# Expert weight streaming: chunks loaded in pairs by one DMA, with the slot map, landing semaphores and transposed-operand column order changed to match

A Trainium2 kernel in raw Bass, reviewed for correctness before it was run.

## The reference

~~~python
import jax, jax.numpy as jnp
from jax import lax
import numpy as np
D_MODEL = 1024
BATCH = 1
SEQ = 512
DEPTH = 1
D_MIX = D_MODEL
D_HGRN = D_MIX // 2
HGRN_HEAD_DIM = 128
HGRN_HEADS = D_HGRN // HGRN_HEAD_DIM
HGRN_CHUNK = 64
D_ATTN = D_MIX - D_HGRN
ATTN_HEAD_DIM = 64
ATTN_HEADS = D_ATTN // ATTN_HEAD_DIM
DILATED_PATTERNS = ((128, 1), (512, 4), (2048, 16))
D_IN_PROJ = 4 * D_HGRN + 3 * D_ATTN
N_EXPERTS = 32
TOP_K = 4
D_EXPERT = D_MODEL
SWIGLU_ALPHA = 1.702
SWIGLU_LIMIT = 7.0
MOE_BLOCK = 128
NORM_EPS = 1e-6
kernel_name = 'hymba_hgrn2_dilated_moe_block'
def _rmsnorm(x, g):
    xf = x.astype(jnp.float32)
    r = lax.rsqrt(jnp.mean(xf * xf, axis=-1, keepdims=True) + NORM_EPS)
    return (xf * r).astype(x.dtype) * g
def _head_rmsnorm(o, g, n_heads):
    B, S, W = o.shape
    of = o.astype(jnp.float32).reshape(B, S, n_heads, W // n_heads)
    of = of * lax.rsqrt(jnp.mean(of * of, axis=-1, keepdims=True) + NORM_EPS)
    return of.reshape(B, S, W).astype(o.dtype) * g
def _hgrn2(q, f_logit, v, lb):
    B, S, H, K = q.shape
    C = HGRN_CHUNK
    NC = S // C
    f = lb + (1.0 - lb) * jax.nn.sigmoid(f_logit)
    log_f = jnp.log(f)
    k = 1.0 - f
    def to_chunks(t):
        return t.reshape(B, NC, C, H, t.shape[-1]).transpose(1, 0, 3, 2, 4)
    causal = jnp.tril(jnp.ones((C, C), dtype=bool))
    def step(state, inp):
        qc, kc, vc, gc = inp
        b = jnp.cumsum(gc, axis=2)
        o_inter = jnp.einsum('bhtk,bhkv->bhtv', qc * jnp.exp(b), state)
        diff = b[:, :, :, None, :] - b[:, :, None, :, :]
        decay = jnp.exp(jnp.where(causal[:, :, None], diff, -jnp.inf))
        scores = jnp.einsum('bhtk,bhsk,bhtsk->bhts', qc, kc, decay)
        o_intra = jnp.einsum('bhts,bhsv->bhtv', scores, vc)
        b_last = b[:, :, -1:, :]
        new_state = (jnp.exp(b_last[:, :, 0, :])[..., None] * state
                     + jnp.einsum('bhsk,bhsv->bhkv', kc * jnp.exp(b_last - b), vc))
        return new_state, o_inter + o_intra
    V = v.shape[-1]
    s0 = jnp.zeros((B, H, K, V), jnp.float32)
    _, o = lax.scan(step, s0, (to_chunks(q), to_chunks(k), to_chunks(v), to_chunks(log_f)))
    return o.transpose(1, 0, 3, 2, 4).reshape(B, S, H * V)
def _dilated_pattern(q, k, v, window, dil):
    B, S, H, Dh = q.shape
    blk = window // dil
    span = dil * blk
    L = -(-S // span) * span
    M = L // dil
    nb = M // blk
    def to_classes(t):
        t = jnp.pad(t, ((0, 0), (0, L - S), (0, 0), (0, 0)))
        return t.reshape(B, M, dil, H, Dh).transpose(0, 2, 1, 3, 4).reshape(B, dil, nb, blk, H, Dh)
    def with_prev(t):
        prev = jnp.pad(t, ((0, 0), (0, 0), (1, 0), (0, 0), (0, 0), (0, 0)))[:, :, :-1]
        return jnp.concatenate([prev, t], axis=3)
    qc = to_classes(q)
    kw = with_prev(to_classes(k))
    vw = with_prev(to_classes(v))
    s = jnp.einsum('brnqhd,brnkhd->brnhqk', qc, kw) * (Dh ** -0.5)
    qi = jnp.arange(blk)[:, None]
    ki = jnp.arange(2 * blk)[None, :]
    dist = qi + blk - ki
    band = (dist >= 0) & (dist <= blk)
    has_prev = (jnp.arange(nb) > 0)[:, None, None] | (ki >= blk)[None]
    mask = band[None] & has_prev
    s = jnp.where(mask[None, None, :, None], s, -jnp.inf)
    m = jnp.max(s, axis=-1, keepdims=True)
    p = jnp.exp(s - m)
    den = jnp.sum(p, axis=-1)
    den_q = jnp.transpose(den, (0, 1, 2, 4, 3))
    o = jnp.einsum('brnhqk,brnkhd->brnqhd', p, vw) / den_q[..., None]
    lse = jnp.transpose(m[..., 0], (0, 1, 2, 4, 3)) + jnp.log(den_q)
    def from_classes(t):
        t = t.reshape((B, dil, M) + t.shape[4:])
        t = jnp.moveaxis(t, 1, 2)
        return t.reshape((B, L) + t.shape[3:])[:, :S]
    return from_classes(o), from_classes(lse)
def _dilated_mixture(q, k, v):
    outs = []
    lses = []
    for window, dil in DILATED_PATTERNS:
        o_p, lse_p = _dilated_pattern(q, k, v, window, dil)
        outs.append(o_p)
        lses.append(lse_p)
    wts = jax.nn.softmax(jnp.stack(lses, axis=0), axis=0)
    return jnp.sum(jnp.stack(outs, axis=0) * wts[..., None], axis=0)
def _clamped_swiglu(u):
    glu = jnp.minimum(u[..., ::2], SWIGLU_LIMIT)
    lin = jnp.clip(u[..., 1::2], -SWIGLU_LIMIT, SWIGLU_LIMIT)
    return glu * jax.nn.sigmoid(SWIGLU_ALPHA * glu) * (lin + 1.0)
def _moe(h, router_w, router_b, w_up, b_up, w_down, b_down):
    N, D = h.shape
    NK = N * TOP_K
    logits = (h @ router_w + router_b).astype(jnp.float32)
    top_vals, top_idx = lax.top_k(logits, TOP_K)
    gates = jax.nn.softmax(top_vals, axis=-1)
    flat_e = top_idx.reshape(-1)
    flat_tok = jnp.arange(NK, dtype=jnp.int32) // TOP_K
    order = jnp.argsort(flat_e)
    sorted_e = flat_e[order]
    sorted_tok = flat_tok[order]
    counts = jnp.bincount(flat_e, length=N_EXPERTS)
    padded = (counts + MOE_BLOCK - 1) // MOE_BLOCK * MOE_BLOCK
    pad_end = jnp.cumsum(padded)
    pad_start = pad_end - padded
    start = jnp.cumsum(counts) - counts
    dest = pad_start[sorted_e] + jnp.arange(NK, dtype=jnp.int32) - start[sorted_e]
    R = NK + N_EXPERTS * MOE_BLOCK
    NB = R // MOE_BLOCK
    xbuf = jnp.zeros((R, D), h.dtype).at[dest].set(h[sorted_tok])
    block_e = jnp.clip(jnp.searchsorted(pad_end, jnp.arange(NB) * MOE_BLOCK, side='right'),
                       0, N_EXPERTS - 1)
    def expert_block(args):
        xb, e = args
        u = xb @ w_up[e] + b_up[e]
        return _clamped_swiglu(u) @ w_down[e] + b_down[e]
    ybuf = lax.map(expert_block, (xbuf.reshape(NB, MOE_BLOCK, D), block_e)).reshape(R, D)
    y = ybuf[dest] * gates.reshape(-1)[order][:, None].astype(ybuf.dtype)
    return jnp.zeros((N, D), h.dtype).at[sorted_tok].add(y)
def setup_inputs(seed: int = 0) -> dict:
    key = jax.random.key(seed)
    ks = jax.random.split(key, 16)
    f32 = jnp.float32
    nrm = lambda k, shape, scale: jax.random.normal(k, shape, f32) * scale
    return {
        'x': jax.random.normal(ks[0], (BATCH, SEQ, D_MODEL), f32),
        'norm1_g': 1.0 + nrm(ks[1], (DEPTH, D_MODEL), 0.02),
        'w_in': nrm(ks[2], (DEPTH, D_MODEL, D_IN_PROJ), D_MODEL ** -0.5),
        'hgrn_lb_logits': nrm(ks[3], (DEPTH + 1, D_HGRN), 0.5),
        'hgrn_norm_g': 1.0 + nrm(ks[4], (DEPTH, D_HGRN), 0.02),
        'attn_norm_g': 1.0 + nrm(ks[5], (DEPTH, D_ATTN), 0.02),
        'w_out': nrm(ks[6], (DEPTH, D_MIX, D_MODEL), D_MIX ** -0.5),
        'norm2_g': 1.0 + nrm(ks[7], (DEPTH, D_MODEL), 0.02),
        'router_w': nrm(ks[8], (DEPTH, D_MODEL, N_EXPERTS), D_MODEL ** -0.5),
        'router_b': nrm(ks[9], (DEPTH, N_EXPERTS), 0.01),
        'w_up': nrm(ks[10], (DEPTH, N_EXPERTS, D_MODEL, 2 * D_EXPERT), D_MODEL ** -0.5),
        'b_up': nrm(ks[11], (DEPTH, N_EXPERTS, 2 * D_EXPERT), 0.01),
        'w_down': nrm(ks[12], (DEPTH, N_EXPERTS, D_EXPERT, D_MODEL), D_EXPERT ** -0.5),
        'b_down': nrm(ks[13], (DEPTH, N_EXPERTS, D_MODEL), 0.01),
        'final_norm_g': 1.0 + nrm(ks[14], (D_MODEL,), 0.02),
    }
def reference(x, norm1_g, w_in, hgrn_lb_logits, hgrn_norm_g, attn_norm_g, w_out, norm2_g,
              router_w, router_b, w_up, b_up, w_down, b_down, final_norm_g):
    B, S, D = x.shape
    f32 = jnp.float32
    lb_all = jnp.cumsum(jax.nn.softmax(hgrn_lb_logits.astype(f32), axis=0), axis=0)
    splits = [D_HGRN, 2 * D_HGRN, 3 * D_HGRN, 4 * D_HGRN, 4 * D_HGRN + D_ATTN, 4 * D_HGRN + 2 * D_ATTN]
    for l in range(DEPTH):
        h = _rmsnorm(x, norm1_g[l])
        proj = h @ w_in[l]
        hq, hf, hi, hg, aq, ak, av = jnp.split(proj, splits, axis=-1)
        lb = lb_all[l].reshape(HGRN_HEADS, HGRN_HEAD_DIM)
        to_h = lambda t: t.astype(f32).reshape(B, S, HGRN_HEADS, HGRN_HEAD_DIM)
        o_a = _hgrn2(to_h(hq), to_h(hf), to_h(hi), lb).astype(x.dtype)
        o_a = _head_rmsnorm(o_a, hgrn_norm_g[l], HGRN_HEADS) * jax.nn.silu(hg)
        to_a = lambda t: t.astype(f32).reshape(B, S, ATTN_HEADS, ATTN_HEAD_DIM)
        o_b = _dilated_mixture(to_a(aq), to_a(ak), to_a(av)).reshape(B, S, D_ATTN).astype(x.dtype)
        o_b = _head_rmsnorm(o_b, attn_norm_g[l], ATTN_HEADS)
        x = x + jnp.concatenate([o_a, o_b], axis=-1) @ w_out[l]
        h2 = _rmsnorm(x, norm2_g[l]).reshape(B * S, D)
        x = x + _moe(h2, router_w[l], router_b[l], w_up[l], b_up[l], w_down[l], b_down[l]).reshape(B, S, D)
    return _rmsnorm(x, final_norm_g)
_drawn_inputs = setup_inputs
def setup_inputs(seed=0):
    import zlib
    import numpy as np
    out = dict(_drawn_inputs(seed))
    spreads = {}
    factors = {'hgrn_norm_g': 3.163, 'b_up': 8.0, 'b_down': 8.0, 'final_norm_g': 2.872}
    for name, (base, spread) in spreads.items():
        noise = np.random.default_rng([zlib.crc32(name.encode()), seed]).standard_normal(out[name].shape)
        drawn = base * np.exp(spread * noise) if base else spread * noise
        out[name] = __import__('jax').numpy.asarray(drawn.astype(out[name].dtype))
    for name, factor in factors.items():
        out[name] = (out[name] * factor).astype(out[name].dtype)
    return out
~~~

## The kernel before

This version passed the check below.

Parts that the change does not touch are left out, as marked.

~~~python
import math
from contextlib import ExitStack
import numpy as np
import concourse.bass as bass
from concourse import mybir
F32 = mybir.dt.float32
F32R = mybir.dt.float32r
I32 = mybir.dt.int32
ALU = mybir.AluOpType
ACT = mybir.ActivationFunctionType
AX = mybir.AxisListType
P = 128
SEQ = 512
TT = SEQ // P
D = 1024
DK = D // P
HALF = D // 2
HH = 4
AH = 8
DH = HALF // AH
CH = 32
NCH = SEQ // CH
NE = 32
TOPK = 4
NF = 2 * D
EPS = 1e-6
ALPHA = 1.702
LIMIT = 7.0
SILU_LIMIT = ALPHA * LIMIT / (1.0 + math.exp(-ALPHA * LIMIT))
PATTERNS = ((128, 1), (512, 4), (2048, 16))
MAXX = 16
NEG = -1e30
RAW = 12
SPL = 6
UPC = DK
DNC = DK // 2
NC = UPC + DNC
PH = P // 2
PAIRS = (NE - 4) // 2
SMALLS = (NE - 2) // 2
# ... lines 41 to 69 left out
def hybrid_moe_block(nc, x, norm1_g, w_in, lb_logits, hgrn_g, attn_g, w_out, norm2_g, router_w,
# ... lines 71 to 75 left out
    normed_dram = nc.dram_tensor("normed_rows", (SEQ + P, D), F32, kind="Internal").ap()
    acc_dram = nc.dram_tensor("residual_rows", (SEQ + P, D), F32, kind="Internal").ap()
    ctx = ExitStack()
    with ctx:
        sems = {}
        def S(name):
            if name not in sems:
                sems[name] = ctx.enter_context(nc.semaphore(name))
# ... lines 84 to 90 left out
        CW = max(b for _, b in where.values())
        C = at("shape_consts", [P, CW])
# ... lines 93 to 96 left out
        fm0 = top[0]
        bias_hl = at("bias_hl", [64, NF + D], F32R)
        pos_t = at("pos_t", [P, TT, NE + 2])
        vals_t = at("vals_t", [P, TT, NE + 2, 2])
# ... lines 101 to 104 left out
        CNT = at("counts_i", [P, 2 * MAXX + 8], I32)
# ... lines 106 to 109 left out
        X = at("x_rows", [P, TT, D])
        ht0 = top[0]
        HT = at("h_T", [P, DK, SEQ])
        wb0 = top[0]
        Wb = at("w_buf", [P, 2, DK, 512])
        fk0 = top[0]
        F = at("f_T", [P, HH, SEQ])
        K = at("k_T", [P, HH, SEQ])
        Q = at("q_T", [P, HH, SEQ])
        g0 = top[0]
        G = at("gate_T", [P, HH, SEQ])
        v0 = top[0]
        V = at("v_rows", [P, TT, HALF])
        AQ = at("aq_T", [P, 4, SEQ])
        AK = at("ak_T", [P, 4, SEQ])
        AV = at("av_rows", [P, TT, HALF])
        oa0 = top[0]
        OA = at("attn_rows", [P, TT, HALF])
        rw_sb = at("router_w_sb", [P, DK, NE])
        hg0 = top[0]
        QE = at("q_mid", [P, 2, SEQ])
        KE = at("k_mid", [P, 2, SEQ])
        QB = at("q_start", [P, 2, SEQ])
        KD = at("k_end", [P, 2, SEQ])
        B = at("log_decay", [P, SEQ])
        DD = at("decay_to_mid", [P, SEQ])
        DE = at("decay_to_end", [P, SEQ])
        KDT = at("k_end_rows", [P, 2, TT, P])
        A = at("intra_T", [P, 2, TT, P])
        ST = at("states", [P, NCH, P])
        R = at("o_norm", [P, SEQ])
        RM = at("o_mean", [P, SEQ])
        RN = at("o_newton", [P, SEQ])
        SQ = at("o_sq", [P, SEQ])
        vec_rows = at("vec_rows", [24, P])
        HX = over("h_high", [P, DK, SEQ], ht0, F32R)
        HL = over("h_low", [P, DK, SEQ], shared, F32R)
        WPH = over("w_in_high", [P, 4, DK, P], wb0, F32R)
        WPL = over("w_in_low", [P, 4, DK, P], wb0 + 16384, F32R)
        WPR = over("w_in_raw", [P, 2, DK, P], oa0)
        XN = over("x_scaled", [P, TT, D], fk0)
        junk = over("x_sq", [P, D], g0)
        ZR = over("zero_rows", [P, D], hg0)
        E = over("scores", [P, 2, 1280], fk0)
        PTs = over("probs_T", [P, 2, 1280], fk0 + 10240)
        osq = over("attn_sq", [P, TT, DH], fk0 + 20480)
        assert fk0 + 20480 + 1024 <= g0
        H2T = HT[:, 0:HH, :].rearrange("p k s -> p (k s)").rearrange("p (b k m) -> p b k m", b=2, m=P)
        H2 = over("h2_rows", [P, TT, D], v0)
        G2 = over("g2_rows", [P, D], v0 + 16384)
        bias_raw = over("bias_raw", [64, NF + D], v0 + 20480)
        LG = over("router_work", [P, 8, TT * NE], oa0)
        assert v0 + 20480 + 12288 <= oa0 and oa0 + 8192 <= hg0
        top[0] = hg0
        end = top[0] + 46 * 1024 + 512
        assert end <= nc.sbuf_usable_end, (end, nc.sbuf_usable_end)
        slot_at = [(hg0 if n < 6 else fk0 - 6 * 8192 if n < 9 else fk0 - RAW * 8192) + n * 8192 for n in range(RAW)]
        raw = [over(f"w_raw{n}", [P, NF], slot_at[n]) for n in range(RAW)]
        wl = [over(f"w_low{n}", [P, NF], slot_at[n], F32R) for n in range(RAW)]
        assert fk0 + 3 * 8192 <= g0
        wh = over("w_high", [P, SPL, NF], g0, F32R)
        assert g0 + SPL * 8192 <= hg0
        top[0] = shared
        XG = at("gathered", [P, D])
        xh = at("x_high", [P, DK, P], F32R)
        xl = at("x_low", [P, DK, P], F32R)
        gl0 = top[0]
        GL = at("glu", [P, D])
        LN = at("lin", [P, D])
        SG = at("sig", [P, D])
        ah = at("a_high", [P, DK, P], F32R)
        al0 = top[0]
        al = at("a_low", [P, DK, P], F32R)
        y0 = top[0]
        Y = at("y_rows", [P, D])
        BSU = at("bias_sel_up", [64, P], F32R)
        BSD = at("bias_sel_down", [64, P], F32R)
        BSU2 = at("bias_sel_up_half", [64, P], F32R)
        BSD2 = at("bias_sel_down_half", [64, P], F32R)
        ID = at("expert_ids", [P, NE + 1], I32)
        ES = at("bias_row_at", [64, NE + 1])
        small_row = at("small_row", [P, NE])
        IDXG = at("gather_rows", [P, 1], I32)
        IDXS = at("scatter_rows", [P, 1], I32)
        assert top[0] <= fk0 - 3 * 8192
        SEL = over("slot_sel", [P, TT, P], y0)
        FU = over("up_fold", [P, NF], gl0 + 4096, F32R)
        FY = over("down_fold", [P, D], y0, F32R)
        FM = over("fold", [P, P], fm0, F32R)
# ... lines 199 to 201 left out
        TA = over("turn_sel", [P, TOPK, TT, P], gl0 + 4096)
        TB = over("turn_vals", [P, TOPK, TT, NE, 2], gl0)
        TW = over("turn_work", [P, TOPK, TT, NE], al0)
        TP = over("turn_pos_work", [P, TOPK, TT, NE], al0 + 2048)
        XF = over("final_rows", [P, TT, D], shared)
        GF = over("final_g_rows", [P, D], shared + 16384)
        YF = over("final_out", [P, TT, D], shared + 16384 + 4096)
        PS = ctx.enter_context(nc.psum_tensor("psum", [P, 8, 512], F32))
# ... lines 210 to 232 left out
        BETWEEN = ("g", "aq", "ak", "av")
        for h in range(HH):
            g = BETWEEN[h]
            kv = [("kv", h, j) for j in range(4)]
            jobs += [("kdT", h), ("sc", h)] + ([(g, 0)] + kv if g != "av" else kv + [(g, 0)])
            jobs += [(g, 1), ("o", h), (g, 2), ("ss", h), (g, 3)]
        jobs += [("qk", 0, i) for i in range(TT)]
        for h in range(AH):
            if h + 1 < AH:
                jobs += [("qk", h + 1, i) for i in range(TT)]
            jobs += [("xa", n) for n in ([h - 1] if 1 <= h < AH - 1 else [])]
            jobs += [("pt", h, c) for c in range(3)] + [("pv", h)]
        LATE_SHARES = (2 * TT - 2, 2 * TT - 1)
# ... lines 246 to 263 left out
            eng.wait_ge(bank_free[n % 8], n // 8 + 1)
        def free_sem(*name):
            return bank_free[number[name] % 8]
        def full_sem(*name):
            return bank_full[number[name] % 8]
        GROUPS = {"f": 1, "g": 3, "q": 0, "v": 2, "aq": 4, "ak": 5, "av": 6}
        GORDER = ["f", "q", "v", "g", "aq", "ak", "av"]
        def used(eng, c):
            g = GORDER[c // 4]
            full(eng, g, 3 if g in ("v", "av") else c % 4)
        KB = {0: 0, 1: 512, 3: 896, 2: 1024}
        EOFF = [128 * i * (i + 1) // 2 for i in range(TT)]
        U = PS[:, 0:4, :]
        Yp = PS[:, 4:6, :]
        T = PS[:, 6:8, :].rearrange("p b (k m) -> p (b k) m", m=P)
        Tflat = PS[:, 6:8, :].rearrange("p b f -> p (b f)")
        Uflat = PS[:, 0:4, :].rearrange("p b (f two) -> p (b f) two", two=2)
        Yflat = PS[:, 4:6, :].rearrange("p b f -> p (b f)")
        raw_landed = [S(f"raw_landed{s}") for s in range(RAW)]
        wh_ready, wl_ready, chunk_used = S("wh_ready"), S("wl_ready"), S("chunk_used")
        t_full, t_free = S("t_full"), S("t_free")
        sel_ready, idxg_ready, idxs_ready = S("sel_ready"), S("idxg_ready"), S("idxs_ready")
        slot_ready, turns_ready = S("slot_ready"), S("turns_ready")
        gathered, acc_added, blocks_added = S("gathered"), S("acc_added"), S("blocks_added")
        xh_ready, ah_ready, bsu_ready, bsd_ready = S("xh_ready"), S("ah_ready"), S("bsu_ready"), S("bsd_ready")
        u_free, lin_ready, lin_clipped, a_ready = S("u_free"), S("lin_ready"), S("lin_clipped"), S("a_ready")
        y_ready, y_full = S("y_ready"), S("y_full")
        u_half, u_folded, y_half = S("u_half"), S("u_folded"), S("y_half")
        order_ready, ids_ready = S("order_ready"), S("ids_ready")
        class Chunks:
            def __init__(self, reg, mul, off):
                self.reg, self.mul, self.off = reg, mul, off
            def count(self, n, extra=0):
                return self.reg * self.mul + (self.off + n + extra)
            def slot(self, n, ring):
                return (self.off + n) % ring
            def turn(self, n, ring):
                return self.reg * (self.mul // ring) + (self.off + n) // ring
            def starts(self, n):
                return self.off + n if self.mul == 0 else NC + n
        CHUNKS = [("up", c) for c in range(UPC)] + [("down", c) for c in range(DNC)]
        FIRST = Chunks(0, 0, 0)
        SECOND = Chunks(0, 0, UPC)
        END = Chunks(0, 0, UPC + NC * (NE - 1))
        THIRD = Chunks(0, 0, UPC + NC)
        LAST = Chunks(0, 0, UPC + NC * (NE - 2))
        def big_chunks(i):
            return Chunks(i, 2 * NC, UPC + 2 * NC)
        def small_chunks(i):
            return Chunks(i, 2 * NC, UPC + 3 * NC)
        def over_chunks(j):
            return Chunks(j, NC, NC * NE)
        SEL0, SEL1, X0, TURNS, X1 = range(5)
        def use_a(e):
# ... lines 318 to 320 left out
        OVER = use_x(NE) + 2
        block = ctx.enter_context(nc.Block())
        @block.sync
        def _(sp):
# ... lines 325 to 332 left out
            sp.dma_start(rb_row[0:1, :], router_b).then_inc(S("rb_in"), 16)
            for c in range(4 * len(GORDER)):
                if c == 2:
                    sp.wait_ge(S("zero_rows"), 1)
                    sp.dma_start(acc_dram[SEQ:SEQ + P, :], ZR[:, :]).then_inc(S("zeros_out"), 16)
                    sp.dma_start(normed_dram[SEQ:SEQ + P, :], ZR[:, :]).then_inc(S("zeros_out"), 16)
                if c == 4:
                    sp.dma_start(rw_sb[:, :, :], router_w.rearrange("(k p) n -> p k n", p=P)).then_inc(S("rw_in"), 16)
                if c >= 2:
                    sp.wait_ge(S("w_in_low"), c - 1)
                col = GROUPS[GORDER[c // 4]] * 512 + c % 4 * P
                sp.dma_start(WPR[:, c % 2, :, :], w_in[:, col:col + P].rearrange("(k p) n -> p k n", p=P)
                             ).then_inc(S(f"w_in{c % 2}"), 16)
            full(sp, "av", 3)
            for n in range(2):
                sp.dma_start(Wb[:, n, :, :], w_out[:, n * 512:(n + 1) * 512].rearrange("(k p) n -> p k n", p=P)
                             ).then_inc(S(f"w_out{n}"), 16)
            sp.dma_start(X[:, :, :], xv).then_inc(S("x_again"), 16)
            def load(q, n, m, e):
                kind, c = CHUNKS[n]
                if q.starts(m) >= RAW:
                    sp.wait_ge(chunk_used, q.count(m, 1 - RAW))
                if kind == "up":
                    src = w_up[bass.ds(e, 1), c * P:(c + 1) * P, :].rearrange("e p n -> p (e n)")
                    dst = raw[q.slot(m, RAW)][:, :]
                else:
                    src = w_down[bass.ds(e, 1), 2 * c * P:2 * (c + 1) * P, :].rearrange("e (p t) n -> p (e t n)", t=2)
                    dst = raw[q.slot(m, RAW)][:, :]
                sp.dma_start(dst, src).then_inc(raw_landed[q.slot(m, RAW)], 16)
            def step(q, e_up, e_down, first=0):
                for n in range(first, NC):
                    e = e_up if n < UPC else e_down
                    if e is not None:
                        load(q, n, n if e_up is not None else n - UPC, e)
            freed(sp, "o", HH - 1)
            for n in range(6):
                load(FIRST, n, n, 0)
            sp.wait_ge(S("attn_read"), AH)
            sp.dma_start(G2[:, :], norm2_g.to_broadcast([P, D])).then_inc(S("g2_in"), 16)
            sp.dma_start(bias_raw[0:NE, 0:NF], b_up).then_inc(S("bias_in"), 16)
            sp.dma_start(bias_raw[0:NE, NF:NF + D], b_down).then_inc(S("bias_in"), 16)
            sp.dma_start(bias_raw[NE:2 * NE, 0:NF], b_up).then_inc(S("bias_in"), 16)
            sp.dma_start(bias_raw[NE:2 * NE, NF:NF + D], b_down).then_inc(S("bias_in"), 16)
            load(FIRST, 6, 6, 0)
            load(FIRST, 7, 7, 0)
            load(SECOND, 0, 0, 1)
            accv = acc_dram[0:SEQ, :].rearrange("(t p) d -> p t d", p=P)
            norv = normed_dram[0:SEQ, :].rearrange("(t p) d -> p t d", p=P)
            for i in range(TT):
                for n in range(2):
                    freed(sp, "x2", i, n)
                sp.dma_start(accv[:, i, :], X[:, i, :]).then_inc(S("rows_out"), 16)
                sp.wait_ge(S("h2_rows"), i + 1)
                sp.dma_start(norv[:, i, :], H2[:, i, :]).then_inc(S("rows_out"), 16)
            for n in range(1, 4):
                load(SECOND, n, n, 1)
            step(SECOND, 1, 0, first=4)
            def expert_at(n):
                return sp.value_load(ID[0:1, bass.ds(n, 1)], min_val=0, max_val=NE - 1)
            sp.wait_ge(ids_ready, 1)
            e2 = expert_at(2)
            step(THIRD, e2, 1)
            with sp.Fori(0, PAIRS) as i:
                e_before, e_big, e_small = expert_at(i * 2 + 2), expert_at(i * 2 + 3), expert_at(i * 2 + 4)
                step(big_chunks(i), e_big, e_before)
                step(small_chunks(i), e_small, e_big)
            e30, e31 = expert_at(NE - 2), expert_at(NE - 1)
            step(LAST, e31, e30)
            step(END, None, e31)
            sp.wait_ge(S("items_ready"), 1)
            nx = sp.value_load(CNT[0:1, 0:1], min_val=0, max_val=MAXX)
            with sp.Fori(0, MAXX) as j:
                with sp.If(nx > j):
                    ex = sp.value_load(CNT[0:1, bass.ds(j + MAXX, 1)], min_val=0, max_val=NE - 1)
                    step(over_chunks(j), ex, ex)
            sp.wait_ge(blocks_added, nx + (NE + 1))
# ... lines 409 to 417 left out
        def _(pool):
            pool.memset(warm[:, 0:1], 1.0).then_inc(S("warm"), 1)
            pool.memset(ZR[:, :], 0.0).then_inc(S("zero_rows"), 1)
            def gather(g, col, x_before, rows=P):
                if x_before is not None:
                    pool.wait_ge(gathered, g * 16)
                    pool.wait_ge(t_full, x_before + 1)
                pool.sem_inc(S("rows_wanted"), 1)
                pool.tensor_copy(IDXG[:, 0:1], row_t[:, bass.ds(col, 1)]).then_inc(idxg_ready, 1)
                pool.wait_ge(idxg_ready, g + 1)
                pool.sem_inc(S("gathers_begun"), 1)
                pool.indirect_dma_start(XG[0:rows, :], None, normed_dram, bass.IndirectOffsetOnAxis(IDXG[0:rows, 0:1], 0)
                                        ).then_inc(gathered, 16)
            def scatter(q, col, rows=P):
                pool.tensor_copy(IDXS[:, 0:1], row_t[:, bass.ds(col, 1)]).then_inc(idxs_ready, 1)
                pool.wait_ge(y_ready, q + 1)
                pool.wait_ge(idxs_ready, q + 1)
                pool.sem_inc(S("scatters_begun"), 1)
                pool.indirect_dma_start(acc_dram, bass.IndirectOffsetOnAxis(IDXS[0:rows, 0:1], 0), Y[0:rows, :], None,
                                        compute_op=ALU.add).then_inc(acc_added, 16)
                pool.wait_ge(acc_added, (q + 1) * 16)
                pool.sem_inc(blocks_added, 1)
            def expert_at(n):
                return pool.value_load(ID[0:1, bass.ds(n, 1)], min_val=0, max_val=NE)
            pool.wait_ge(S("zeros_out"), 32)
            pool.wait_ge(S("rows_out"), 32 * TT)
# ... lines 444 to 485 left out
        def _(act):
# ... lines 487 to 530 left out
            def projected(h, j):
                g = BETWEEN[h]
                full(act, g, j)
                if g == "g":
                    act.activation(G[:, j, :], bank(g, j), ACT.Sigmoid).then_inc(S("g_sig"), 1)
                else:
                    buf = {"aq": AQ, "ak": AK, "av": AV}[g]
                    act.activation(buf[:, j, :], bank(g, j), ACT.Copy).then_inc(free_sem(g, j), 1)
# ... lines 539 to 558 left out
            for h in range(AH):
# ... lines 560 to 564 left out
                for c in range(3):
# ... lines 566 to 568 left out
                    if h >= 2:
                        full(act, "pv", h - 2)
                    lo, hi = (0, 512) if c == 0 else (1024, 1280)
                    act.activation(PTs[:, h % 2, lo:hi], bank("pt", h, c)[:, 0:hi - lo], ACT.Copy
                                   ).then_inc(free_sem("pt", h, c), 1)
# ... lines 574 to 578 left out
                               ).then_inc(free_sem("oT", j), 1)
            for i in range(TT + 1):
                if i < TT:
                    for n in range(2):
                        freed(act, "x2", i, n)
                    act.activation(H2[:, i, :], X[:, i, :], ACT.Square, accum_out=ss2[:, i:i + 1]).then_inc(S("ss2"), 1)
                    act.wait_ge(S("mean_eps"), 3 + i)
                    root(act, r2[:, i:i + 1], ss2[:, i:i + 1])
                if i:
                    full(act, "h2T", i - 1, 1)
                    if i >= 3:
                        full(act, "lg", i - 3)
                    act.activation(H2T[:, (i - 1) % 2, 4:8, :], bank("h2T", i - 1, 1).rearrange("p (k m) -> p k m", m=P),
                                   ACT.Copy).then_inc(free_sem("h2T", i - 1, 1), 1)
            act.wait_ge(S("lg_shifted"), 1)
            act.activation(LG[:, 1, :], LG[:, 1, :], ACT.Exp).then_inc(S("lg_exp"), 1)
            act.activation(warm[:, 2:3], warm[:, 0:1], ACT.Silu).then_inc(S("tables"), 1)
            def cast(q, n, m):
                act.wait_ge(raw_landed[q.slot(m, RAW)], (q.turn(m, RAW) + 1) * 16)
                if q.starts(m) >= SPL:
                    act.wait_ge(chunk_used, q.count(m, 1 - SPL))
                act.activation(wh[:, q.slot(m, SPL), :], raw[q.slot(m, RAW)][:, :], ACT.Copy).then_inc(wh_ready, 1)
            def x_high(use, rows=P):
                act.wait_ge(t_full, use + 1)
                act.activation(xh[:, :, 0:rows], T[:, :, 0:rows], ACT.Copy).then_inc(xh_ready, 1)
            def a_high(use, rows=P):
                act.wait_ge(t_full, use + 1)
                act.activation(ah[:, :, 0:rows], T[:, :, 0:rows], ACT.Copy, scale=1.0 / ALPHA).then_inc(ah_ready, 1)
            def up_low_rows(q, up_chunks_end):
                act.wait_ge(chunk_used, up_chunks_end)
                act.wait_ge(a_ready, q)
                act.activation(FU[PH:P, :], U[PH:P, :, :].rearrange("p b f -> p (b f)"), ACT.Copy).then_inc(u_half, 1)
            def down_low_rows(q, down_chunks_end):
                act.wait_ge(chunk_used, down_chunks_end)
                act.wait_ge(blocks_added, q + 1)
                act.activation(FY[PH:P, :], Yflat[PH:P, :], ACT.Copy).then_inc(y_half, 1)
            def silu(q, up_chunks_end):
                act.wait_ge(chunk_used, up_chunks_end)
                if not isinstance(q, int) or q:
                    act.wait_ge(a_ready, q)
                act.activation(LN[:, :], Uflat[:, :, 1], ACT.Copy, bias=1.0).then_inc(lin_ready, 1)
                act.activation(SG[:, :], Uflat[:, :, 0], ACT.Silu, scale=ALPHA).then_inc(u_free, 1)
            def silu_half(fold):
                act.wait_ge(u_folded, fold + 1)
                act.activation(LN[0:PH, :], Uflat[0:PH, :, 1], ACT.Copy, bias=1.0).then_inc(lin_ready, 1)
                act.activation(SG[0:PH, :], Uflat[0:PH, :, 0], ACT.Silu, scale=ALPHA).then_inc(u_free, 1)
            def gated(q, column, rows=P):
                act.wait_ge(y_full, q + 1)
                act.wait_ge(blocks_added, q + 1)
                act.activation(Y[0:rows, :], Yflat[0:rows, :], ACT.Copy, scale=gate_t[0:rows, bass.ds(column, 1)]).then_inc(y_ready, 1)
            def expert_at(n):
                return act.value_load(ID[0:1, bass.ds(n, 1)], min_val=0, max_val=NE - 1)
            def big_step(p, q, fold=None, y_col=None, first=0):
                for n in range(first, NC):
                    cast(q, n, n)
                    if n == 1 and y_col is not None:
                        gated(p - 2, y_col)
                    if n == 3:
                        a_high(use_a(p - 1), P if fold is None else PH)
                    if n == 10:
                        silu(p, q.count(UPC - 1, 1))
                        x_high(use_x(p + 1), PH)
            def small_step(p, q, fold, y_col, y_half_rows):
                for n in range(NC):
                    cast(q, n, n)
                    if n == 1 and y_half_rows:
                        down_low_rows(p - 2, q.count(0))
                    if n == 3:
                        a_high(use_a(p - 1))
                    if n == 4:
                        gated(p - 2, y_col, PH if y_half_rows else P)
                    if n == 10:
                        up_low_rows(p, q.count(UPC - 1, 1))
                        x_high(use_x(p + 1))
                    if n == 11:
                        silu_half(fold)
            act.wait_ge(S("front_done"), 1)
            for n in range(SPL - 1):
                cast(FIRST, n, n)
            x_high(X0)
            act.wait_ge(S("turn_sels"), 1)
            for n in range(SPL - 1, UPC):
                cast(FIRST, n, n)
            cast(SECOND, 0, 0)
            cast(SECOND, 1, 1)
            act.wait_ge(chunk_used, FIRST.count(UPC - 1, 1))
            x_high(X1)
            silu(0, FIRST.count(UPC - 1, 1))
            big_step(1, SECOND, first=2)
            act.wait_ge(ids_ready, 1)
# ... lines 669 to 698 left out
        def _(dve):
            link_count = [0]
            def link(ins):
                link_count[0] += 1
                ins.then_inc(S("dve_link"), 1)
                dve.wait_ge(S("dve_link"), link_count[0])
            def mean_eps(dst, src, n):
                dve.tensor_scalar(dst, src, 1.0 / n, EPS, ALU.mult, ALU.add).then_inc(S("mean_eps"), 1)
            roots = [0]
            def refined(r, mean, tmp):
# ... lines 709 to 937 left out
            def order_experts():
# ... lines 939 to 948 left out
                link(dve.tensor_scalar(perm[0:NE, :], cst("iota")[0:NE, 0:NE + 1], place, None, ALU.is_equal))
                dve.tensor_scalar(diag[0:NE, :], ident[0:NE, 0:NE], is_small, None, ALU.mult).then_inc(order_ready, 1)
                link(dve.tensor_scalar(BSU2[:, PH:P], ones[0:64, 0:PH], 0.0, None, ALU.mult))
                link(dve.tensor_scalar(BSD2[:, PH:P], ones[0:64, 0:PH], 0.0, None, ALU.mult))
# ... lines 953 to 1000 left out
            def slot_rows(use, col):
                dve.wait_ge(t_full, use + 1)
                dve.tensor_tensor(row_t[:, bass.ds(col, 1)], Tflat[:, 0:1], cst("dump_row")[:, 0:1], ALU.add
                                  ).then_inc(slot_ready, 1)
                dve.tensor_copy(gate_t[:, bass.ds(col, 1)], Tflat[:, 1:2]).then_inc(t_free, 1)
            def turn_values():
                sel, pos = LG[:, 2, :], LG[:, 7, :]
# ... lines 1008 to 1022 left out
            def turn_rows():
# ... lines 1024 to 1026 left out
                dve.tensor_copy(row_t[:, NE:NE + 2], dump.broadcast_to([P, 2]))
                dve.tensor_scalar(row_t[:, 2:NE], rows[:, 2:NE, 0], dump, None, ALU.add).then_inc(turns_ready, 1)
                dve.tensor_copy(gate_t[:, 2:NE], rows[:, 2:NE, 1]).then_inc(t_free, 1)
            def split(q, m):
                dve.wait_ge(wh_ready, q.count(m, 1))
                dve.tensor_tensor(wl[q.slot(m, RAW)][:, :], raw[q.slot(m, RAW)][:, :],
                                  wh[:, q.slot(m, SPL), :].bitcast(F32), ALU.subtract).then_inc(wl_ready, 1)
            def x_low(g):
                dve.wait_ge(xh_ready, g + 1)
# ... lines 1036 to 1053 left out
            def of_place(n):
                return ES[:, bass.ds(n, 1)]
            def swiglu(q, rows=P):
                dve.wait_ge(lin_ready, q + 1)
                dve.tensor_scalar(LN[0:rows, :], LN[0:rows, :], LIMIT + 1.0, 1.0 - LIMIT, ALU.min, ALU.max).then_inc(lin_clipped, 1)
                dve.wait_ge(u_free, q + 1)
                dve.wait_ge(lin_clipped, q + 1)
                dve.scalar_tensor_tensor(GL[0:rows, :], SG[0:rows, :], SILU_LIMIT, LN[0:rows, :], ALU.min, ALU.mult).then_inc(a_ready, 1)
            def big_step(p, q, half_before, first=0):
                for n in range(first, NC):
                    split(q, n)
# ... lines 1065 to 1148 left out
        def _(pe):
# ... lines 1150 to 1159 left out
            pe.wait_ge(S("vec_in"), 64)
            pe.transpose(begin("vec")[:, 0:24], vec_rows[:, :], ident[0:24, 0:24]).then_inc(full_sem("vec"), 1)
            for k in range(DK):
                o = blocks("hT", k)
# ... lines 1164 to 1170 left out
            def project(g, j):
                c = 4 * GORDER.index(g) + j
                rows = g in ("v", "av")
                pe.wait_ge(S("w_in_low"), c - j + 4 if rows else c + 1)
                o = begin(g, j)
                for k in range(DK):
# ... lines 1177 to 1287 left out
            for j in range(4):
                o = blocks("oT", j)
                for i in range(TT):
                    ins = pe.transpose(o[:, i, :], OA[:, i, j * P:(j + 1) * P], ident)
                ins.then_inc(full_sem("oT", j), 1)
            for j in range(4):
# ... lines 1294 to 1296 left out
            for i in range(TT + 2):
# ... lines 1298 to 1303 left out
                for n in range(2):
                    if 1 <= i <= TT:
                        pe.wait_ge(S("h2_rows"), i)
                        o = blocks("h2T", i - 1, n)
                        for k in range(4):
                            c = (4 * n + k) * P
                            ins = pe.transpose(o[:, k, :], H2[:, i - 1, c:c + P], ident)
                        ins.then_inc(full_sem("h2T", i - 1, n), 1)
                if i >= 2:
# ... lines 1313 to 1329 left out
            def select(n, use, col):
                pe.wait_ge(sel_ready, n * TT + TT)
                pe.wait_ge(t_free, use)
                for i in range(TT):
                    ins = pe.matmul(Tflat[:, 0:2], SEL[:, i, :], vals_t[:, i, bass.ds(col, 1), :].rearrange("p a b -> p (a b)"),
                                    start=(i == 0), stop=(i == TT - 1))
                ins.then_inc(t_full, 1)
            def turns():
                pe.wait_ge(S("turn_sels"), 1)
                pe.wait_ge(t_free, TURNS)
                for i in range(TT):
                    for k in range(TOPK):
                        ins = pe.matmul(Tflat[:, 0:2 * NE], TA[:, k, i, :], TB[:, k, i, :, :].rearrange("p e o -> p (e o)"),
                                        start=(i + k == 0), stop=(i + k == TT + TOPK - 2))
                ins.then_inc(t_full, 1)
            def order():
                pe.wait_ge(order_ready, 1)
                pe.matmul(Yflat[:, 0:NE], cst("tok")[0:NE, 0:1].broadcast_to([NE, P]), perm[0:NE, 0:NE], start=True, stop=True)
                pe.matmul(Yflat[0:64, 64:64 + NE + 1], twice[0:NE, :], perm[0:NE, :], start=True, stop=True)
                pe.matmul(Yflat[:, 128:128 + NE], ones[0:NE, :], diag[0:NE, :], start=True, stop=True).then_inc(S("order_full"), 1)
            def x_transposed(g, use, rows=P):
                pe.wait_ge(gathered, (g + 1) * 16)
                pe.wait_ge(t_free, use)
                if rows < P:
                    pe.sem_inc(S("half_turns"), 1)
                for k in range(DK):
                    ins = pe.transpose(T[:, k, 0:rows], XG[0:rows, k * P:(k + 1) * P], ident[0:rows, 0:rows])
                ins.then_inc(t_full, 1)
            def a_transposed(q, use, rows=P):
                pe.wait_ge(a_ready, q + 1)
                pe.wait_ge(t_free, use)
                if rows < P:
                    pe.sem_inc(S("half_turns"), 1)
                for k in range(DK):
                    at_k = k // 2 * 2 * P + k % 2
                    ins = pe.transpose(T[:, k, 0:rows], GL[0:rows, at_k:at_k + 2 * P - 1:2], ident[0:rows, 0:rows])
                ins.then_inc(t_full, 1)
            def products(o, passes, width, first=False, last=False):
                for n, (x_part, w_part) in enumerate(passes):
                    for j in range(width // 512):
                        ins = pe.matmul(o[:, j, :], x_part, w_part[:, j * 512:(j + 1) * 512], start=(first and n == 0),
                                        stop=(last and n == len(passes) - 1))
                return ins
            def passes(high, low, w_high, w_low):
                return (low, w_high), (high, w_high), (high, w_low)
            def half_passes(both, w_high, w_low):
                return (both, w_high), (both, w_low)
            def up(p, sel=None):
                pe.wait_ge(bsu_ready, p + 1)
                pe.wait_ge(t_free, use_x(p) + 1)
                if not isinstance(p, int) or p:
                    pe.wait_ge(u_free, p)
                for j in range(4):
                    pe.matmul(U[:, j, :], (BSU if sel is None else sel)[:, :], bias_hl[:, j * 512:(j + 1) * 512], start=True, stop=False)
            def up_chunk(q, c):
                pe.wait_ge(wl_ready, q.count(c, 1))
                s = q.slot(c, SPL)
                products(U, passes(xh[:, c, :], xl[:, c, :], wh[:, s, :], wl[q.slot(c, RAW)][:, :]), NF, last=(c == UPC - 1)).then_inc(chunk_used, 1)
            def up_chunk_half(q, c):
                pe.wait_ge(wl_ready, q.count(c, 1))
                s = q.slot(c, SPL)
                products(U, half_passes(xh[:, c, :], wh[:, s, :], wl[q.slot(c, RAW)][:, :]), NF, last=(c == UPC - 1)).then_inc(chunk_used, 1)
            def up_fold(fold):
                pe.wait_ge(u_half, fold + 1)
# ... lines 1394 to 1396 left out
            def down(p, a_use):
                pe.wait_ge(t_free, a_use + 1)
                if not isinstance(p, int) or p:
                    pe.wait_ge(y_ready, p)
            def down_chunk(q, m, c):
                pe.wait_ge(wl_ready, q.count(m, 1))
                s = q.slot(m, SPL)
                for t in range(2):
                    k, w = 2 * c + t, slice(t * D, (t + 1) * D)
                    ins = products(Yp, passes(ah[:, k, :], al[:, k, :], wh[:, s, w], wl[q.slot(m, RAW)][:, w]), D, first=(k == 0))
                ins.then_inc(chunk_used, 1)
            def down_bias(p):
                pe.wait_ge(bsd_ready, p + 1)
                for j in range(2):
                    ins = pe.matmul(Yp[:, j, :], BSD[:, :], bias_hl[:, NF + j * 512:NF + (j + 1) * 512], start=False, stop=True)
                ins.then_inc(y_full, 1)
            def down_bias_half(p):
                pe.wait_ge(bsd_ready, p + 1)
                for j in range(2):
                    pe.matmul(Yp[:, j, :], BSD2[:, :], bias_hl[:, NF + j * 512:NF + (j + 1) * 512], start=True, stop=False)
            def down_chunk_half(q, m, c):
                pe.wait_ge(wl_ready, q.count(m, 1))
                s = q.slot(m, SPL)
                for t in range(2):
                    k, w = 2 * c + t, slice(t * D, (t + 1) * D)
                    ins = products(Yp, half_passes(ah[:, k, :], wh[:, s, w], wl[q.slot(m, RAW)][:, w]), D, last=(k == DK - 1))
                ins.then_inc(chunk_used, 1)
            def down_fold(fold):
                pe.wait_ge(y_half, fold + 1)
# ... lines 1426 to 1505 left out
def kernel(**inputs):
# ... lines 1507 to 1514 left out
    args = [nc.dram_tensor(name, a.shape, mybir.dt.from_np(a.dtype), kind="ExternalInput").ap() for name, a in arrays.items()]
    out = nc.dram_tensor("out", (1, SEQ, D), F32, kind="ExternalOutput").ap()
# ... lines 1517 to 1520 left out
~~~

## The change

Each expert's weight stream is fetched with half as many DMAs, each moving two 8 KiB-per-partition chunks into one 16 KiB pair of adjacent slots. To keep every partition's source run contiguous, a partition takes two neighbouring rows of `w_up` or four of `w_down`. The transposes that build the stationary operands pick columns with stride 2 and stride 4, so the contraction rows still line up. Landing is counted per pair, while casting, splitting and multiplying still work chunk by chunk.

~~~diff
--- before.py
+++ after.py
@@ -162,9 +162,11 @@
         assert v0 + 20480 + 12288 <= oa0 and oa0 + 8192 <= hg0
         top[0] = hg0
         end = top[0] + 46 * 1024 + 512
         assert end <= nc.sbuf_usable_end, (end, nc.sbuf_usable_end)
-        slot_at = [(hg0 if n < 6 else fk0 - 6 * 8192 if n < 9 else fk0 - RAW * 8192) + n * 8192 for n in range(RAW)]
+        pair_at = [hg0, hg0 + 16384, hg0 + 32768, fk0 + 8192, fk0 - 8192, fk0 - 24576]
+        pair_raw = [over(f"w_raw_pair{n}", [P, 2 * NF], pair_at[n]) for n in range(RAW // 2)]
+        slot_at = [pair_at[n // 2] + n % 2 * 8192 for n in range(RAW)]
         raw = [over(f"w_raw{n}", [P, NF], slot_at[n]) for n in range(RAW)]
         wl = [over(f"w_low{n}", [P, NF], slot_at[n], F32R) for n in range(RAW)]
         assert fk0 + 3 * 8192 <= g0
         wh = over("w_high", [P, SPL, NF], g0, F32R)
@@ -278,9 +280,9 @@
         T = PS[:, 6:8, :].rearrange("p b (k m) -> p (b k) m", m=P)
         Tflat = PS[:, 6:8, :].rearrange("p b f -> p (b f)")
         Uflat = PS[:, 0:4, :].rearrange("p b (f two) -> p (b f) two", two=2)
         Yflat = PS[:, 4:6, :].rearrange("p b f -> p (b f)")
-        raw_landed = [S(f"raw_landed{s}") for s in range(RAW)]
+        raw_landed = [S(f"raw_landed{s}") for s in range(RAW // 2)]
         wh_ready, wl_ready, chunk_used = S("wh_ready"), S("wl_ready"), S("chunk_used")
         t_full, t_free = S("t_full"), S("t_free")
         sel_ready, idxg_ready, idxs_ready = S("sel_ready"), S("idxg_ready"), S("idxs_ready")
         slot_ready, turns_ready = S("slot_ready"), S("turns_ready")
@@ -347,46 +349,43 @@
             for n in range(2):
                 sp.dma_start(Wb[:, n, :, :], w_out[:, n * 512:(n + 1) * 512].rearrange("(k p) n -> p k n", p=P)
                              ).then_inc(S(f"w_out{n}"), 16)
             sp.dma_start(X[:, :, :], xv).then_inc(S("x_again"), 16)
-            def load(q, n, m, e):
+            def load_pair(q, n, m, e):
                 kind, c = CHUNKS[n]
                 if q.starts(m) >= RAW:
-                    sp.wait_ge(chunk_used, q.count(m, 1 - RAW))
+                    sp.wait_ge(chunk_used, q.count(m, 2 - RAW))
                 if kind == "up":
-                    src = w_up[bass.ds(e, 1), c * P:(c + 1) * P, :].rearrange("e p n -> p (e n)")
-                    dst = raw[q.slot(m, RAW)][:, :]
+                    src = w_up[bass.ds(e, 1), c * P:(c + 2) * P, :].rearrange("e (p t) n -> p (e t n)", t=2)
                 else:
-                    src = w_down[bass.ds(e, 1), 2 * c * P:2 * (c + 1) * P, :].rearrange("e (p t) n -> p (e t n)", t=2)
-                    dst = raw[q.slot(m, RAW)][:, :]
-                sp.dma_start(dst, src).then_inc(raw_landed[q.slot(m, RAW)], 16)
+                    src = w_down[bass.ds(e, 1), 2 * c * P:2 * (c + 2) * P, :].rearrange("e (p t) n -> p (e t n)", t=4)
+                pair = q.slot(m, RAW) // 2
+                sp.dma_start(pair_raw[pair][:, :], src).then_inc(raw_landed[pair], 16)
             def step(q, e_up, e_down, first=0):
-                for n in range(first, NC):
+                for n in range(first, NC, 2):
                     e = e_up if n < UPC else e_down
                     if e is not None:
-                        load(q, n, n if e_up is not None else n - UPC, e)
+                        load_pair(q, n, n if e_up is not None else n - UPC, e)
             freed(sp, "o", HH - 1)
-            for n in range(6):
-                load(FIRST, n, n, 0)
+            for n in range(0, 6, 2):
+                load_pair(FIRST, n, n, 0)
             sp.wait_ge(S("attn_read"), AH)
             sp.dma_start(G2[:, :], norm2_g.to_broadcast([P, D])).then_inc(S("g2_in"), 16)
             sp.dma_start(bias_raw[0:NE, 0:NF], b_up).then_inc(S("bias_in"), 16)
             sp.dma_start(bias_raw[0:NE, NF:NF + D], b_down).then_inc(S("bias_in"), 16)
             sp.dma_start(bias_raw[NE:2 * NE, 0:NF], b_up).then_inc(S("bias_in"), 16)
             sp.dma_start(bias_raw[NE:2 * NE, NF:NF + D], b_down).then_inc(S("bias_in"), 16)
-            load(FIRST, 6, 6, 0)
-            load(FIRST, 7, 7, 0)
-            load(SECOND, 0, 0, 1)
+            load_pair(FIRST, 6, 6, 0)
             accv = acc_dram[0:SEQ, :].rearrange("(t p) d -> p t d", p=P)
             norv = normed_dram[0:SEQ, :].rearrange("(t p) d -> p t d", p=P)
             for i in range(TT):
                 for n in range(2):
                     freed(sp, "x2", i, n)
                 sp.dma_start(accv[:, i, :], X[:, i, :]).then_inc(S("rows_out"), 16)
                 sp.wait_ge(S("h2_rows"), i + 1)
                 sp.dma_start(norv[:, i, :], H2[:, i, :]).then_inc(S("rows_out"), 16)
-            for n in range(1, 4):
-                load(SECOND, n, n, 1)
+            for n in range(0, 4, 2):
+                load_pair(SECOND, n, n, 1)
             step(SECOND, 1, 0, first=4)
             def expert_at(n):
                 return sp.value_load(ID[0:1, bass.ds(n, 1)], min_val=0, max_val=NE - 1)
             sp.wait_ge(ids_ready, 1)
@@ -593,9 +592,9 @@
             act.wait_ge(S("lg_shifted"), 1)
             act.activation(LG[:, 1, :], LG[:, 1, :], ACT.Exp).then_inc(S("lg_exp"), 1)
             act.activation(warm[:, 2:3], warm[:, 0:1], ACT.Silu).then_inc(S("tables"), 1)
             def cast(q, n, m):
-                act.wait_ge(raw_landed[q.slot(m, RAW)], (q.turn(m, RAW) + 1) * 16)
+                act.wait_ge(raw_landed[q.slot(m, RAW) // 2], (q.turn(m, RAW) + 1) * 16)
                 if q.starts(m) >= SPL:
                     act.wait_ge(chunk_used, q.count(m, 1 - SPL))
                 act.activation(wh[:, q.slot(m, SPL), :], raw[q.slot(m, RAW)][:, :], ACT.Copy).then_inc(wh_ready, 1)
             def x_high(use, rows=P):
@@ -1352,18 +1351,17 @@
                 pe.wait_ge(t_free, use)
                 if rows < P:
                     pe.sem_inc(S("half_turns"), 1)
                 for k in range(DK):
-                    ins = pe.transpose(T[:, k, 0:rows], XG[0:rows, k * P:(k + 1) * P], ident[0:rows, 0:rows])
+                    ins = pe.transpose(T[:, k, 0:rows], XG[0:rows, k // 2 * 2 * P + k % 2:(k // 2 + 1) * 2 * P:2], ident[0:rows, 0:rows])
                 ins.then_inc(t_full, 1)
             def a_transposed(q, use, rows=P):
                 pe.wait_ge(a_ready, q + 1)
                 pe.wait_ge(t_free, use)
                 if rows < P:
                     pe.sem_inc(S("half_turns"), 1)
                 for k in range(DK):
-                    at_k = k // 2 * 2 * P + k % 2
-                    ins = pe.transpose(T[:, k, 0:rows], GL[0:rows, at_k:at_k + 2 * P - 1:2], ident[0:rows, 0:rows])
+                    ins = pe.transpose(T[:, k, 0:rows], GL[0:rows, k // 4 * 4 * P + k % 4:(k // 4 + 1) * 4 * P:4], ident[0:rows, 0:rows])
                 ins.then_inc(t_full, 1)
             def products(o, passes, width, first=False, last=False):
                 for n, (x_part, w_part) in enumerate(passes):
                     for j in range(width // 512):
~~~

## The check

The check is the build for the chip, then a run in the instruction-level simulator with its race detector on. The run must end, and the outputs must be finite and agree with the reference within bounds. The ways it can end:

A. it passes
B. a data race: two accesses to the same memory (SBUF, PSUM or DRAM) that nothing orders, a PSUM bank conflict among them
C. a semaphore race: a wait that different increments can meet, or an increment or clear that is not ordered with a wait and can change what the wait sees
D. deadlock or hang: instructions wait on each other for ever, whether the build finds the cycle, the simulator stops, or the run times out
E. NaN or inf turns up in an output or on the way
F. wrong values: finite, but they differ from the reference by more than the check allows
G. a read of memory that was never written or still holds another tile's data, or an access out of bounds
H. the build refuses the kernel: no space, an operand or instruction that the hardware rules do not allow, or a check of the builder such as low-precision accumulation
I. the chip stops the program with an error

## The review, before the run

**Row order of the operands (most able to give wrong values).**
- An up pair at even `c` puts row `c*128 + 2p + t` in slot `c + t`. Chunk k therefore holds rows `(k//2)*256 + 2p + k%2`. `x_transposed` takes `XG` columns from `k // 2 * 2 * P + k % 2` with step 2, the same set.
- A down pair puts row `512*(c/2) + 4p + t` at offset `t*1024`. Chunk c holds t=0,1 and chunk c+1 holds t=2,3. `down_chunk` and `down_chunk_half` use `k = 2*c+t`, so operand k needs rows `(k//4)*512 + 4p + k%4`. `a_transposed` takes exactly those.
- Slice lengths: spans 256 and 255 at step 2, and 512 to 509 at step 4, all give 128 elements. The old code already used span 255 at step 2. The largest stop is 1024, equal to D.
- Biases, fold and output columns do not depend on contraction order. Only the summation order changes.

**Slot map.**
- Pairs 0–2 cover hg0 to hg0+49152, the same extent as old slots 0–5.
- Pairs 5, 4, 3 start at fk0-24576, fk0-8192 and fk0+8192, each 16384 long. They tile fk0-24576 to fk0+24576 with no overlap. That end is g0, and the lower bound still meets `assert top[0] <= fk0 - 3 * 8192`.

**Early loads over live buffers.**
- Pair 3 overwrites parts of `E`, `PTs` and `osq`. It is issued after `sp.wait_ge(S("attn_read"), AH)`, as old slots 7 and 8 were at those addresses.
- Pair 4 straddles `Wb` and `E`, so it needs both attention and the output projection finished. `load_pair(SECOND, 0, 0, 1)` now comes after the loop over `freed(sp, "x2", i, n)`, which also follows `attn_read`.
- Pair 5 lies in `Wb` and is loaded there too.
- Pairs 0–2 keep `freed(sp, "o", HH - 1)`.

**Pair alignment.** The stream offsets 0, 8, 20, 32, 44, 368, 380 and 384 are all even, as are RAW, NC and UPC. No pair straddles the ring end or the up/down border. END uses m=0 and 2, slots 8 and 10.

**Reuse of a slot in flight.** The second chunk of a pair needs chunk m+1-12 used, so the count is m+2-12, which is `q.count(m, 2 - RAW)`.
- SECOND n=4 is chunk 12 and waits for 2, which frees chunks 0 and 1.
- THIRD m=0 is chunk 20 and waits for 10, which frees chunks 8 and 9.
- `chunk_used` comes after cast, split and matmul, so it covers reads of `raw` and the in-place `wl`.
- Loads that skip the wait have `starts` at most 10, and these are first uses of their pairs.

**Landing counts.** One DMA per pair per turn adds 16. Both casts wait for `(q.turn(m, RAW) + 1) * 16`, and m and m+1 share a turn. The next DMA on that semaphore follows `chunk_used`, so two increments cannot mix. The DVE read follows through `wh_ready`.

**Progress.** The load of m needs chunk m-11 used. The cast already needs chunk m-6 through `q.count(m, 1 - SPL)`, so the load wait is weaker and adds no cycle. SP reaches `ids_ready` after `chunk_used` of 8, as before. Moving SECOND 0 behind the row stores blocks nothing, because ACT casts it only after `front_done`.

**Build.** The source run is 4096 contiguous fp32 per partition, 16 KiB. The DMA page of the Trainium skill raises concern for rows above 64 KiB or above 65,535 descriptors per engine. The rearrange form was already used for `w_down`. A step-4 fp32 transpose input differs from the accepted step-2 one only in stride.

**Least trusted place.** The pairing of the stride-4 `GL` columns with the four-row `w_down` layout deserves the least trust, followed by pair 4 across the `Wb`/`E` border. Both hold when worked out. What remains is any use of `load`, `raw_landed` or contiguous `XG` in lines not shown.

Chances: A 91%, B 2%, C 1%, D 1%, E 0.5%, F 2%, G 0.5%, H 1.5%, I 0.5%.

Forecast: A

## The result

The version read memory that it had not written, or went out of bounds.

~~~text
RuntimeError: Attempt to read data for sbuf tensor w_raw0_108 (id: 65) accessed memory that's potentially conflicting with
  - w_raw_pair0_102 (line 109, 
~~~

## The repair

A later version passed the same check. Against the failing version:

~~~diff
--- before.py
+++ after.py
@@ -160,19 +160,19 @@
         bias_raw = over("bias_raw", [64, NF + D], v0 + 20480)
         LG = over("router_work", [P, 8, TT * NE], oa0)
         assert v0 + 20480 + 12288 <= oa0 and oa0 + 8192 <= hg0
         top[0] = hg0
         end = top[0] + 46 * 1024 + 512
         assert end <= nc.sbuf_usable_end, (end, nc.sbuf_usable_end)
         pair_at = [hg0, hg0 + 16384, hg0 + 32768, fk0 + 8192, fk0 - 8192, fk0 - 24576]
         pair_raw = [over(f"w_raw_pair{n}", [P, 2 * NF], pair_at[n]) for n in range(RAW // 2)]
         slot_at = [pair_at[n // 2] + n % 2 * 8192 for n in range(RAW)]
-        raw = [over(f"w_raw{n}", [P, NF], slot_at[n]) for n in range(RAW)]
+        raw = [pair_raw[n // 2][:, n % 2 * NF:(n % 2 + 1) * NF] for n in range(RAW)]
         wl = [over(f"w_low{n}", [P, NF], slot_at[n], F32R) for n in range(RAW)]
         assert fk0 + 3 * 8192 <= g0
         wh = over("w_high", [P, SPL, NF], g0, F32R)
         assert g0 + SPL * 8192 <= hg0
         top[0] = shared
         XG = at("gathered", [P, D])
         xh = at("x_high", [P, DK, P], F32R)
         xl = at("x_low", [P, DK, P], F32R)
         gl0 = top[0]
~~~

## Why

The fault is a mismatch of tensor names between the writer and the readers of the weight slots. The addresses are right.

The change declares a second set of tensors over the same bytes: `pair_raw = [over(f"w_raw_pair{n}", [P, 2 * NF], pair_at[n]) for n in range(RAW // 2)]`. It keeps the single-slot tensors beside them: `raw = [over(f"w_raw{n}", [P, NF], slot_at[n]) for n in range(RAW)]`. The name suffixes in the message fit this order: `w_raw_pair0_102`, five more pairs, then `w_raw0_108`.

The DMA now writes only through the pair: `sp.dma_start(pair_raw[pair][:, :], src)`. The readers still go through the singles. `cast` reads `raw[q.slot(m, RAW)][:, :]`, and `split` reads the same operand. The old `load` wrote with `dst = raw[q.slot(m, RAW)][:, :]`. Once it is gone, no printed instruction has a `raw` tensor as its destination.

The order of events is as follows.

1. `load_pair(FIRST, 0, 0, 0)` takes `pair = 0 // 2 = 0` and writes 16384 bytes per partition at `hg0` as `w_raw_pair0`. The bytes now belong to that tensor.
2. ACT passes `front_done` and reaches `cast(FIRST, 0, 0)`. Its wait on `raw_landed[0]` for 16 is met by that DMA.
3. The cast reads slot 0 as `w_raw0`. The address is `pair_at[0] + 0`, again `hg0`. No printed instruction has written these bytes through `w_raw0`, and the message fits a simulator that holds them as another tensor's data.

The simulator therefore reports a read of `w_raw0_108` that is "potentially conflicting with" `w_raw_pair0_102`. `split` cannot come earlier for this chunk, because it waits for `wh_ready`, which the cast raises.

Overlapping tensors are not refused as such. `wl` lies on the same bytes under a third name and was accepted before. There the DVE writes `wl` and the PE reads `wl`, so the reader uses the name of the last writer.

The repair is the single line `raw = [pair_raw[n // 2][:, n % 2 * NF:(n % 2 + 1) * NF] for n in range(RAW)]`. Each `raw[n]` becomes a slice of the tensor that the DMA writes. A slot is `NF` = 2048 fp32, or 8192 bytes, so the slice begins at `pair_at[n // 2] + n % 2 * 8192`, which equals `slot_at[n]`. No address, wait or count moves.

The repair cures what the check objected to by giving writer and readers one tensor. It hides no missing order, since `raw_landed` already ordered the DMA before the cast.

The `chunk_used` wait, the stride-2 and stride-4 transposes, the landing counts and the moved `SECOND` load have nothing to do with the fault. The repair leaves all of them as they were, and that version passed.

Some points stay open. The message is cut after its first conflicting tensor and names no instruction, so the cast as the refused reader comes from code order. Whether slots 1 to 11 would each have been refused is not run, though the same reasoning covers them.

## On a chip

Most likely it would do no harm on a chip: the code puts both names at the same addresses, `raw_landed` is waited for in full before the cast, and the repaired version passed with the same addresses and waits. The Trainium skill's page "SBUF — State Buffer" describes an operand as a start address with steps and counts, which leaves no place for a tensor's name. No chip run is shown.

## The review in hindsight

The review forecast A and gave G 0.5%. The gap shows at "**Slot map.**", whose addresses are right but which closed the buffers on byte ranges alone: "Pairs 0–2 cover hg0 to hg0+49152, the same extent as old slots 0–5." "**Landing counts.**" then tied the DMA to the casts by semaphore alone. Neither asked whether the simulator lets a write through one tensor be read through another.

The review never set the DMA's new destination, `pair_raw[pair][:, :]`, beside the operand of `cast`, `raw[q.slot(m, RAW)][:, :]`. These are two separate `over(...)` declarations. With the old `dst = raw[q.slot(m, RAW)][:, :]` deleted, `raw` is read in `cast` and `split` and written by no printed line. Listing the writers of each declared tensor by name would have shown this before any run.

The remark on "the in-place `wl`" passed close by, without asking why that overlap is accepted: it is written under its own name before it is read.

The arithmetic on row order, slot addresses, reuse waits and landing counts agrees with the repaired version, which passed with all of it unchanged.

## What to carry to other kernels

When a change adds a wider tensor over existing buffers, list for each tensor name who writes it and who reads it. Here the simulator refused a name that was read but no longer written, though its bytes were at the right address and properly waited for. Make the narrow buffers slices of the wide tensor, as the repair does. The overlay `wl`, which is written under its own name before it is read, was accepted here; an overlay still needs its waits against every other user of the bytes.
